# A change to a kernel

A Trainium2 kernel in Tile. Each change is traced through the code before it is run; then its result is given, and at the end why.

## The inputs

From the reference program:

~~~python
D_MODEL = 1024
BATCH = 1
SEQ = 1024
DEPTH = 1
POOL_WIDTH = D_MODEL // 2
POOL_WINDOWS = (2, 4, 8, 16)
N_POOL_GROUPS = len(POOL_WINDOWS)
POOL_GROUP = POOL_WIDTH // N_POOL_GROUPS
SSD_HEAD_DIM = 64
SSD_INNER = D_MODEL
SSD_HEADS = SSD_INNER // SSD_HEAD_DIM
SSD_GROUPS = 2
SSD_HPG = SSD_HEADS // SSD_GROUPS
SSD_STATE = 128
CONV_WIDTH = 4
CHUNK = 128
CONV_CH = SSD_INNER + 2 * SSD_GROUPS * SSD_STATE
MIX_WIDTH = POOL_WIDTH + SSD_INNER
OFF_POOL = 0
OFF_Z = OFF_POOL + POOL_WIDTH
OFF_XBC = OFF_Z + SSD_INNER
OFF_DT = OFF_XBC + CONV_CH
IN_WIDTH = OFF_DT + SSD_HEADS
D_FF = 4 * D_MODEL
N_MOD = 6
EPS = 1e-5
kernel_name = "hybrid_pool_ssd_adaln_block"
_drawn_inputs = setup_inputs
def setup_inputs(seed: int = 0) -> dict:
    key = jax.random.key(seed)
    ks = jax.random.split(key, 20)
    f32 = jnp.float32
    L = DEPTH
    x = jax.random.normal(ks[0], (BATCH, SEQ, D_MODEL), f32)
    c = jax.random.normal(ks[1], (BATCH, D_MODEL), f32)
    w_ada = jax.random.normal(ks[2], (L, D_MODEL, N_MOD * D_MODEL), f32) * D_MODEL ** -0.5
    b_ada = jax.random.normal(ks[3], (L, N_MOD * D_MODEL), f32) * 0.02
    g_mix = 1.0 + 0.02 * jax.random.normal(ks[4], (L, D_MODEL), f32)
    w_in = jax.random.normal(ks[5], (L, D_MODEL, IN_WIDTH), f32) * D_MODEL ** -0.5
    conv_w = jax.random.normal(ks[6], (L, CONV_WIDTH, CONV_CH), f32) * CONV_WIDTH ** -0.5
    conv_b = jax.random.normal(ks[7], (L, CONV_CH), f32) * 0.02
    dt0 = jnp.exp(jax.random.uniform(ks[8], (L, SSD_HEADS), f32, np.log(1e-3), np.log(1e-1)))
    dt_bias = dt0 + jnp.log(-jnp.expm1(-dt0))
    a_log = jnp.log(jax.random.uniform(ks[9], (L, SSD_HEADS), f32, 1.0, 16.0))
    d_skip = 1.0 + 0.1 * jax.random.normal(ks[10], (L, SSD_HEADS), f32)
    g_ssd = 1.0 + 0.02 * jax.random.normal(ks[11], (L, SSD_INNER), f32)
    w_pool = jax.random.normal(ks[12], (L, N_POOL_GROUPS, POOL_GROUP, POOL_GROUP), f32) * POOL_GROUP ** -0.5
    pool_scale = 1.0 + 0.1 * jax.random.normal(ks[13], (L, POOL_WIDTH), f32)
    w_out = jax.random.normal(ks[14], (L, MIX_WIDTH, D_MODEL), f32) * MIX_WIDTH ** -0.5
    g_mlp = 1.0 + 0.02 * jax.random.normal(ks[15], (L, D_MODEL), f32)
    w_up = jax.random.normal(ks[16], (L, D_MODEL, D_FF), f32) * D_MODEL ** -0.5
    w_down = jax.random.normal(ks[17], (L, D_FF, D_MODEL), f32) * D_FF ** -0.5
    g_final = 1.0 + 0.02 * jax.random.normal(ks[18], (D_MODEL,), f32)
    return {"x": x, "c": c, "w_ada": w_ada, "b_ada": b_ada, "g_mix": g_mix, "w_in": w_in,
            "conv_w": conv_w, "conv_b": conv_b, "dt_bias": dt_bias, "a_log": a_log,
            "d_skip": d_skip, "g_ssd": g_ssd, "w_pool": w_pool, "pool_scale": pool_scale,
            "w_out": w_out, "g_mlp": g_mlp, "w_up": w_up, "w_down": w_down, "g_final": g_final}
def setup_inputs(seed=0):
    import zlib
    import numpy as np
    out = dict(_drawn_inputs(seed))
    spreads = {}
    factors = {'g_mix': 4.339,
     'conv_b': 6.597,
     'd_skip': 200.0,
     'g_ssd': 18.032,
     'g_mlp': 11.399,
     'g_final': 23.919,
     'pool_scale': 2.974}
    for name, (base, spread) in spreads.items():
        noise = np.random.default_rng([zlib.crc32(name.encode()), seed]).standard_normal(out[name].shape)
        drawn = base * np.exp(spread * noise) if base else spread * noise
        out[name] = __import__('jax').numpy.asarray(drawn.astype(out[name].dtype))
    for name, factor in factors.items():
        out[name] = (out[name] * factor).astype(out[name].dtype)
    return out
~~~

## The kernel

This version passes the check below. Parts that the changes do not touch are left out, as marked.

~~~python
from collections import deque
from contextlib import ExitStack, contextmanager
import concourse.bass as bass
import concourse.tile as tile
from concourse import mybir
from concourse.masks import make_identity
from concourse._compat import with_exitstack
F32 = mybir.dt.float32
F32R = mybir.dt.float32r
BF16 = mybir.dt.bfloat16
AF = mybir.ActivationFunctionType
ALU = mybir.AluOpType
PSUM = bass.MemoryType.PSUM
DRAM = bass.MemoryType.DRAM
P = 128
S = 1024
D = 1024
NT = S // P
KD = D // P
H = 2
HW = 512
POOLW = 512
WINDOWS = (2, 4, 8, 16)
HEADS = 16
HD = 64
OFF_Z = POOLW
OFF_X = OFF_Z + D
OFF_B = OFF_X + D
OFF_C = OFF_B + 256
OFF_DT = OFF_C + 256
DFF = 4 * D
NFG = DFF // HW
EPS = 1e-5
UM = 544
WARM = 7
HEAD_OPS = 4
UH = ((), (0,), (1, 2), (3, 4), (5, 6, 7))
XK = 5
NPF = 2
XS = {5: (4,), 6: (5, 6), 7: (7,)}
WARM2 = 2
XWB = 1
Z0 = 240
DT1 = 20.0
DT2 = 6.0
FIN1 = 5.0
FIN2 = 8.0
N20 = 10.0
N21 = 13.0
G21 = 1.6
ACCB = 2
ZPT = (0, 0, 3)
ZPN = (2, 2, 2)
CONVD = 12.0
ZS = ((240, 512), (512, 768), (768, 1024))
@with_exitstack
def tile_hybrid_block(
    ctx: ExitStack,
    tc: tile.TileContext,
    x: bass.AP,
    c: bass.AP,
    w_ada: bass.AP,
    b_ada: bass.AP,
    g_mix: bass.AP,
    w_in: bass.AP,
    conv_w: bass.AP,
    conv_b: bass.AP,
    dt_bias: bass.AP,
    a_log: bass.AP,
    d_skip: bass.AP,
    g_ssd: bass.AP,
    w_pool: bass.AP,
    pool_scale: bass.AP,
    w_out: bass.AP,
    g_mlp: bass.AP,
    w_up: bass.AP,
    w_down: bass.AP,
    g_final: bass.AP,
    out: bass.AP,
):
    nc = tc.nc
    pe, act, dve, pool, sp = nc.tensor, nc.scalar, nc.vector, nc.gpsimd, nc.sync
    x_r = x[0].rearrange("(t p) d -> p t d", p=P)
    out_r = out.rearrange("(t p) d -> p t d", p=P)
    win_r = w_in[0].rearrange("(k p) e -> p k e", p=P)
    wada_r = w_ada[0].rearrange("(k p) e -> p k e", p=P)
# ... lines 87 to 90 left out
    def pinned(engines=(act, dve, pool, pe)):
        traced = nc.cur_bb.bb.instructions
        last = traced[-1]
        yield
        traced = nc.cur_bb.bb.instructions
        start = next(k for k in reversed(range(len(traced))) if traced[k] is last) + 1
        prev = {}
        for i in traced[start:]:
            if i.engine in [e.engine for e in engines]:
                if i.engine in prev:
                    tc.add_manual_dep(i, prev[i.engine].name, mybir.DependencyInfo(
                        mybir.DependencyClass.NoSync, mybir.DependencyReason.DATA), reason="order")
                prev[i.engine] = i
    def enter(stack, **kw):
        return stack.enter_context(tc.tile_pool(**kw))
# ... lines 106 to 109 left out
    tok = bigp.tile([P, NT, D], F32, name="tok")
    cum_d = dramp.tile([2 * NT, S], F32, name="cum_d")
    ypool_d = dramp.tile([4, P, S], F32, name="ypool_d")
    ident = const.tile([P, P], F32, name="ident")
    make_identity(nc, ident)
    def turn(dst, src):
        return pe.transpose(dst, src, ident)
    ones = const.tile([P, P], F32, name="ones")
    dve.memset(ones, 1.0)
    tri = const.tile([P, P], F32, name="tri")
    pool.affine_select(out=tri, in_=ones, pattern=[[1, P]], compare_op=ALU.is_ge,
                       fill=0.0, base=0, channel_multiplier=-1)
    mid = const.tile([P, P], F32, name="mid")
# ... lines 123 to 125 left out
    low = const.tile([P, P], F32, name="low")
    pool.affine_select(out=low, in_=ones, pattern=[[-1, P]], compare_op=ALU.is_ge,
                       fill=0.0, base=-1, channel_multiplier=1)
    inv = const.tile([P, 16], F32, name="inv")
    for i in range(16):
        pool.memset(inv[:, i:i + 1], 1.0 / (i + 1))
    pc = const.tile([P, 84], F32, name="pc")
    pw = const.tile([P, 60], F32, name="pw")
    dtb = const.tile([P, HEADS], F32, name="dtb")
    nea = const.tile([P, HEADS], F32, name="nea")
    dsk = const.tile([P, HEADS], F32, name="dsk")
    C_C, C_GMIX, C_BADA = 0, 8, 16
    C_GMLP, C_GSSD, C_PSC = 64, 72, 80
    cact = const.tile([P, KD], F32, name="cact")
    sc_m = const.tile([P, KD], F32, name="sc_m")
    sh_m = const.tile([P, KD], F32, name="sh_m")
    sc_f = const.tile([P, KD], F32, name="sc_f")
    sh_f = const.tile([P, KD], F32, name="sh_f")
    ssq = const.tile([P, 32], F32, name="ssq")
    rst = const.tile([P, 32], F32, name="rst")
    mhalf = const.tile([P, 8], F32, name="mhalf")
    dve.memset(mhalf, -0.5)
    def rsqrt_cols(a, b, width, eng=dve):
        m = ssq[:, a:b]
        if width:
            eng.tensor_scalar(out=m, in0=m, scalar1=1.0 / width, scalar2=EPS, op0=ALU.mult, op1=ALU.add)
        pool.tensor_tensor(out=rst[:, a:b], in0=m, in1=mhalf[:, :b - a], op=ALU.pow)
    ring = {}
    def unit(kn, ncol, parts, gate=None):
        n = kn * ncol
        rp, hp, w, rb, hb = ring["now"]
        raw = rp.tile([P, w], F32, name="raw", tag="raw" if w == UM else "raws", bufs=rb)
        rv = raw[:, :n].rearrange("p (k c) -> p k c", c=ncol)
        for c0, c1, src in parts:
            sp.dma_start(out=rv[:, :, c0:c1], in_=src)
        if gate is not None:
            dve.tensor_tensor(out=rv, in0=rv, in1=gate.unsqueeze(1).broadcast_to([P, kn, ncol]), op=ALU.mult)
        hi = hp.tile([P, w], F32R, name="hi", tag="hi", bufs=hb)
        lo = hp.tile([P, w], F32R, name="lo", tag="lo", bufs=hb)
# ... lines 165 to 172 left out
    def prefetch(n):
        while specs and len(ready) < n:
            kn, ncol, parts, gate = specs.popleft()
            ready.append(unit(kn, ncol, parts, gate() if gate is not None else None))
    def get(n, ahead):
        ks = []
        for _ in range(n):
            prefetch(1)
            ks.extend(ready.popleft())
        prefetch(ahead)
        return ks
# ... lines 184 to 186 left out
    def defer(us, fn):
        later.append((clock["t"] + us, fn))
    def flush(all_=False):
        due = [f for f in later if all_ or f[0] <= clock["t"] + 1e-6]
        for f in due:
            later.remove(f)
            f[1]()
    def step(us, n=0):
        clock["t"] += us
        flush()
        for _ in range(n):
            if side:
                side.popleft()()
    def mm3(ps, whi, wlo, a, first, last, weights_first=True):
        ahi, alo = a
        if weights_first:
            pe.matmul(ps, lhsT=whi, rhs=ahi, start=first, stop=False)
            pe.matmul(ps, lhsT=whi, rhs=alo, start=False, stop=False)
            pe.matmul(ps, lhsT=wlo, rhs=ahi, start=False, stop=last)
        else:
            pe.matmul(ps, lhsT=ahi, rhs=whi, start=first, stop=False)
            pe.matmul(ps, lhsT=ahi, rhs=wlo, start=False, stop=False)
            pe.matmul(ps, lhsT=alo, rhs=whi, start=False, stop=last)
    def square_sum(t, cols, dst, junk):
        n = cols.stop - cols.start
        act.activation(out=junk[:, :n], in_=tok[:, t, cols], func=AF.Square, accum_out=ssq[:, dst:dst + 1])
    def split_u(src, scol, bcol, tmp, on_act):
        u = actp.tile([P, 2, HW], F32R, name="u", tag="a")
        act.activation(out=u[:, 0, :], in_=src, func=AF.Identity, scale=scol, bias=bcol)
        if on_act:
            act.activation(out=tmp, in_=src, func=AF.Identity, scale=scol, bias=bcol)
        else:
            dve.tensor_scalar(out=tmp, in0=src, scalar1=scol, scalar2=bcol, op0=ALU.mult, op1=ALU.add)
        dve.tensor_tensor(out=u[:, 1, :], in0=tmp, in1=u[:, 0, :].bitcast(F32), op=ALU.subtract)
        return u
    def ada_reduce(view, accs_, n, ks=range(KD)):
        for k in ks:
            a = accs_[k % 2]
            if k < 2:
                dve.tensor_scalar(out=a, in0=view[:, k, :n], scalar1=cact[:, k:k + 1], scalar2=None, op0=ALU.mult)
            else:
                dve.scalar_tensor_tensor(out=a, in0=view[:, k, :n], scalar=cact[:, k:k + 1], in1=a,
                                         op0=ALU.mult, op1=ALU.add)
    uT = [[None] * H for _ in range(KD)]
    G0 = [(OFF_B, 8), (OFF_C, 10)] + [(OFF_X + P * i, i) for i in range(4)]
    G1 = [(OFF_B + P, 9), (OFF_C + P, 11)] + [(OFF_X + P * i, i) for i in range(4, 8)]
    def feat_specs(off):
        for i in range(2):
            specs.append((4, P, [(0, P, win_r[:, 4 * i:4 * i + 4, off:off + P])], None))
    for k in range(KD):
        specs.append((1, 768, [
            (0, P, win_r[:, k:k + 1, OFF_B:OFF_B + P]),
            (P, 2 * P, win_r[:, k:k + 1, OFF_C:OFF_C + P]),
            (2 * P, 6 * P, win_r[:, k:k + 1, OFF_X:OFF_X + 4 * P])], None))
    st = ExitStack()
    psp = enter(ctx, name="ps", bufs=8, space=PSUM)
    def bank():
        return psp.tile([P, HW], F32, name="bank", tag="bank")
# ... lines 245 to 247 left out
    pr0 = stp.tile([P, 256], F32, name="adaa", tag="adaa", bufs=4)[:, :P]
    pr1 = stp.tile([P, 256], F32, name="adaa", tag="adaa", bufs=4)[:, :P]
# ... lines 250 to 255 left out
    for t in range(4):
        sp.dma_start(out=tok[:, t, :], in_=x_r[:, t, :])
    warm = stp.tile([P, 1], F32, name="warm")
    act.activation(out=warm, in_=ones[:, 0:1], func=AF.Tanh)
    def params():
        pst = bank()
        turn(pst[:, 0:P], pr1[:, :])
        act.copy(pc[:, 64:84], pst[:, 64:84])
        act.mul(pw, pst[:, 0:60], 0.5)
    cth = stp.tile([P, KD], F32, name="cth")
    chf = stp.tile([P, KD], F32, name="chf")
    def utmp():
        return stp.tile([P, HW], F32, name="utmp", tag="utmp", bufs=2)
    def row_rs(t, eng=dve):
        square_sum(t, slice(0, D), t, utmp().bitcast(BF16))
        rsqrt_cols(t, t + 1, D, eng)
    def row_scale(t, on_act, cols=slice(0, D)):
        v = tok[:, t, cols]
        if on_act:
            act.activation(out=v, in_=v, func=AF.Copy, scale=rst[:, t:t + 1])
        else:
            dve.tensor_scalar(out=v, in0=v, scalar1=rst[:, t:t + 1], scalar2=None, op0=ALU.mult)
    warm_ps = bank()
    def busy(n):
        for _ in range(n):
            pe.matmul(warm_ps[:, 0:P], lhsT=ident, rhs=ones, start=True, stop=True)
    def transpose_x(k, h, ps):
        for i in range(4):
            turn(ps[:, i * P:(i + 1) * P], tok[:, 4 * h + i, k * P:(k + 1) * P])
    ada_w = {}
    def ada_load(k):
        t = stp.tile([P, KD, 256], F32, name="adaw", tag="adaw", bufs=3)
        n = 4 if k == 0 else 1
        w = KD // n
        for j in range(n):
            ks = slice(j * w, (j + 1) * w)
            for f in range(2):
                sp.dma_start(out=t[:, ks, f * P:(f + 1) * P], in_=wada_r[:, ks, f * D + k * P:f * D + (k + 1) * P])
        ada_w[k] = t
    ada_a = {}
    def ada_dve(k, ks=range(KD)):
        if ks.start == 0:
            ada_a[k] = [stp.tile([P, 256], F32, name="adaa", tag="adaa", bufs=4) for _ in range(2)]
        ada_reduce(ada_w[k], ada_a[k], 256, ks)
        if ks.stop == KD:
            dve.tensor_tensor(out=ada_a[k][0], in0=ada_a[k][0], in1=ada_a[k][1], op=ALU.add)
    def ada_pe(k):
        ps = bank()
        pa, pb = ps[:, 0:1], ps[:, 1:2]
        for f, p_ in enumerate((pa, pb)):
            pe.matmul(p_, lhsT=ada_a[k][0][:, f * P:(f + 1) * P], rhs=ones[:, 0:1], start=True, stop=True)
        ada_cols(k, pa, pb)
    def ada_cols(k, pa, pb):
        dve.tensor_tensor(out=sh_m[:, k:k + 1], in0=pa, in1=pc[:, C_BADA + k:C_BADA + k + 1], op=ALU.add)
        dve.scalar_tensor_tensor(out=sc_m[:, k:k + 1], in0=pb,
                                 scalar=pc[:, C_BADA + 8 + k:C_BADA + 9 + k],
                                 in1=pc[:, C_GMIX + k:C_GMIX + k + 1], op0=ALU.add, op1=ALU.mult)
    def ada_u(k):
        uT[k][0] = split_u(stage.pop(k), sc_m[:, k:k + 1], sh_m[:, k:k + 1], utmp(), False)
    stage = {}
    def stage_x(k):
        ps = bank()
        transpose_x(k, 0, ps)
        stage[k] = stp.tile([P, HW], F32, name="stage", tag="stage", bufs=4)
        act.copy(stage[k], ps)
    ring["now"] = (stp, stp, 768, 2, 2)
    kw = []
    with pinned((act, dve, pool, pe)):
        row_rs(0)
        row_scale(0, False)
        row_rs(1)
        pst = bank()
        turn(pst[:, 0:P], pr0[:, :])
        busy(WARM)
        dve.tensor_copy(out=pc[:, 0:64], in_=pst[:, 0:64])
        dve.tensor_scalar(out=chf, in0=pc[:, 0:8], scalar1=0.5, scalar2=None, op0=ALU.mult)
        row_scale(1, False)
        row_rs(2)
        act.activation(out=cth, in_=pc[:, 0:8], func=AF.Tanh, scale=0.5)
        dve.scalar_tensor_tensor(out=cact, in0=cth, scalar=1.0, in1=chf, op0=ALU.add, op1=ALU.mult)
        for j in (8, 32):
            sl = pc[:, C_BADA + j:C_BADA + j + 8]
            dve.tensor_scalar(out=sl, in0=sl, scalar1=1.0, scalar2=None, op0=ALU.add)
        row_scale(2, False, slice(0, HW))
        row_rs(3)
        row_scale(2, True, slice(HW, D))
        spec = specs.popleft()
        raw0 = stp.tile([P, 768], F32, name="raw", tag="raws", bufs=2)
        for c0, c1, src in spec[2]:
            sp.dma_start(out=raw0[:, c0:c1].unsqueeze(1), in_=src)
        ada_load(0)
        acc = [stp.tile([P, 256], F32, name="adaa", tag="adaa", bufs=4)[:, :P] for _ in range(2)]
        hi0 = stp.tile([P, 768], F32R, name="hi", tag="hi", bufs=2)
        lo0 = stp.tile([P, 768], F32R, name="lo", tag="lo", bufs=2)
        def dve_f0(ks):
            for k in ks:
                a = acc[k % 2]
                src = ada_w[0][:, k, 0:P]
                if k < 2:
                    dve.tensor_scalar(out=a, in0=src, scalar1=cact[:, k:k + 1], scalar2=None, op0=ALU.mult)
                else:
                    dve.scalar_tensor_tensor(out=a, in0=src, scalar=cact[:, k:k + 1], in1=a,
                                             op0=ALU.mult, op1=ALU.add)
        pa, pb = bank()[:, 0:1], bank()[:, 0:1]
        def pe_f1(ks):
            for k in ks:
                pe.matmul(pb, lhsT=ada_w[0][:, k, P:2 * P], rhs=cact[:, k:k + 1], start=k == 0, stop=k == KD - 1)
        act.copy(hi0, raw0)
        dve_f0(range(2))
        row_scale(3, False, slice(0, HW))
        row_scale(3, True, slice(HW, D))
        dve_f0(range(2, KD))
        dve.tensor_tensor(out=acc[0], in0=acc[0], in1=acc[1], op=ALU.add)
# ... lines 369 to 379 left out
        kw.append([(hi0, lo0)])
        ada_load(1)
        pool.dma_start(out=pr1[0:48, :], in_=conv_w[0].rearrange("k (r p) -> (k r) p", p=P))
        pool.dma_start(out=pr1[48:60, :], in_=rows(conv_b))
        pool.dma_start(out=pr1[64:72, :], in_=rows(g_mlp))
        pool.dma_start(out=pr1[72:80, :], in_=rows(g_ssd))
        pool.dma_start(out=pr1[80:84, :], in_=rows(pool_scale))
        pool.dma_start(out=dtb, in_=dt_bias.broadcast_to([P, HEADS]))
        pool.dma_start(out=nea, in_=a_log.broadcast_to([P, HEADS]))
        pool.dma_start(out=dsk, in_=d_skip.broadcast_to([P, HEADS]))
    ring["pool_lo"] = True
    kw.append(get(1, 0))
    accs = [bank() for _ in range(6)]
    for k in range(KD):
        if k + 2 < KD:
            ada_load(k + 2)
        if k == 0:
            ada_dve(1)
        whi, wlo = kw[k][0]
        u = uT[k][0]
        for f in range(6):
            if f == 1 and k + 2 < KD:
                stage_x(k + 2)
            if f == (5 if k == 0 else 2) and k + 1 < KD:
                cut = HEAD_OPS if k else 0
                with pinned((dve,)):
                    if cut and k + 2 < KD:
                        ada_dve(k + 2, range(cut))
                    ada_pe(k + 1)
                    ada_u(k + 1)
                    if k + 2 < KD:
                        ada_dve(k + 2, range(cut, KD))
            fs = slice(f * P, (f + 1) * P)
            mm3(accs[f], whi[:, fs], wlo[:, fs], (u[:, 0, :], u[:, 1, :]), k == 0, k == KD - 1)
        if k == 1:
            params()
        if k + 2 < KD:
            kw.append(get(1, 0))
        if k == 5:
            ring["now"] = (unitm, unitm, UM, 4, 6)
            ring["pool_lo"] = False
            for i in range(4):
                specs.append((2, 256, [
                    (0, Z0, win_r[:, 2 * i:2 * i + 2, OFF_Z:OFF_Z + Z0]),
                    (Z0, 256, win_r[:, 2 * i:2 * i + 2, OFF_DT:OFF_DT + HEADS])], None))
            feat_specs(G1[0][0])
        if k == XK:
            prefetch(NPF)
            for t in range(4, 8):
                sp.dma_start(out=tok[:, t, :], in_=x_r[:, t, :])
        for t in XS.get(k, ()):
            row_rs(t, pool)
            if t < 6:
                pool.tensor_tensor(out=tok[:, t, :], in0=tok[:, t, :], in1=rst[:, t:t + 1].broadcast_to([P, D]),
                                   op=ALU.mult)
            else:
# ... lines 436 to 443 left out
    for a, b in ZS:
        for i in range(4):
            specs.append((2, b - a, [(0, b - a, win_r[:, 2 * i:2 * i + 2, OFF_Z + a:OFF_Z + b])], None))
    mx = ExitStack()
    mp = enter(mx, name="mix", bufs=1)
    carry = {ct: mp.tile([P, 4], F32, name=f"carry{ct}") for _, ct in G0}
    z0s = mp.tile([P, NT, Z0], F32, name="z0s")
    dtr = mp.tile([P, NT, HEADS], F32, name="dtr")
    da = mp.tile([P, NT, HEADS], F32, name="da")
    ncum = mp.tile([P, P], F32, name="ncum")
    ea = mp.tile([P, P], F32, name="ea")
    cdec = mp.tile([P, P], F32, name="cdec")
    wdt = mp.tile([P, P], F32, name="wdt")
    dt = mp.tile([P, P], F32, name="dt")
    BC = {}
    def conv_half(ct, h, ps):
        cr = mp.tile([P, 528], F32, name="craw", tag="craw", bufs=2)
        act.copy(cr[:, 3:3 + HW], ps)
        if h == 0:
            pool.memset(cr[:, 0:3], 0.0)
            if ct not in carry:
                carry[ct] = mp.tile([P, 4], F32, name="car", tag="car", bufs=2)
# ... lines 466 to 468 left out
        v = mp.tile([P, 528], F32, name="cv", tag="cv", bufs=3)[:, :HW]
        act.activation(out=v, in_=cr[:, 0:HW], func=AF.Identity, scale=pw[:, ct:ct + 1],
                       bias=pw[:, 48 + ct:49 + ct])
        for k in range(1, 4):
            dve.scalar_tensor_tensor(out=v, in0=cr[:, k:k + HW], scalar=pw[:, 12 * k + ct:12 * k + ct + 1],
                                     in1=v, op0=ALU.mult, op1=ALU.add)
        th = cr[:, 0:HW]
        act.activation(out=th, in_=v, func=AF.Tanh)
        if ct >= 8:
            if ct not in BC:
                nm = "bt" if ct < 10 else "ct"
                BC[ct] = mp.tile([P, S], F32, name=nm, tag=nm, bufs=2)
            dve.scalar_tensor_tensor(out=BC[ct][:, h * HW:(h + 1) * HW], in0=th, scalar=1.0, in1=v,
                                     op0=ALU.add, op1=ALU.mult)
        else:
            dve.scalar_tensor_tensor(out=v, in0=th, scalar=1.0, in1=v, op0=ALU.add, op1=ALU.mult)
            def tr():
                px = bank()
                for i in range(4):
                    turn(px[:, i * P:(i + 1) * P], v[:, i * P:(i + 1) * P])
                act.copy(tok[:, 4 * h:4 * h + 4, ct * P:(ct + 1) * P], px.rearrange("p (t d) -> p t d", d=P))
            defer(CONVD, tr)
    def tok_mm(ps, t, ks):
        h, i = divmod(t, 4)
        for k in range(KD):
            whi, wlo = ks[k]
            u = uT[k][h]
            mm3(ps, whi, wlo, (u[:, 0, i * P:(i + 1) * P], u[:, 1, i * P:(i + 1) * P]), k == 0, k == KD - 1, False)
    def z0_tok(t, ks):
        ps = bank()
        tok_mm(ps[:, :256], t, ks)
        dve.tensor_tensor(out=dtr[:, t, :], in0=ps[:, Z0:256], in1=dtb, op=ALU.add)
        th = accp.tile([P, 272], F32, name="zt", tag="zt", bufs=2)
        act.activation(out=th[:, :Z0], in_=ps[:, :Z0], func=AF.Tanh, scale=0.5)
        dve.scalar_tensor_tensor(out=z0s[:, t, :], in0=th[:, :Z0], scalar=1.0, in1=ps[:, :Z0],
                                 op0=ALU.add, op1=ALU.mult)
    def feat(ks, h):
        ps = bank()
        for k in range(KD):
            whi, wlo = ks[k]
            a = uT[k][h]
            mm3(ps, whi, wlo, (a[:, 0, :], a[:, 1, :]), k == 0, k == KD - 1)
        return ps
    def u_half1(k):
        ps = bank()
        transpose_x(k, 1, ps)
        tmp = mp.tile([P, 528], F32, name="cv", tag="cv", bufs=3)[:, :HW]
        uT[k][1] = split_u(ps, sc_m[:, k:k + 1], sh_m[:, k:k + 1], tmp, k % 2 == 0)
    zu = get(4, 0)
    for t in range(4):
# ... lines 519 to 536 left out
    ax, e_, s_, cumt = (mp.tile([P, HW], F32, name="dec", tag="dec", bufs=4)[:, :P] for _ in range(4))
    xf = dtr.rearrange("p t h -> p (t h)")
    daf = da.rearrange("p t h -> p (t h)")
    tc.keep_in_program_order(act.activation(out=nea, in_=nea, func=AF.Exp))
    dve.scalar_tensor_tensor(out=ax, in0=xf, scalar=-1.0, in1=xf, op0=ALU.mult, op1=ALU.max)
    act.activation(out=e_, in_=ax, func=AF.Exp, scale=-1.0)
    dve.tensor_scalar(out=ax, in0=e_, scalar1=2.0, scalar2=None, op0=ALU.add)
    dve.reciprocal(out=ax, in_=ax)
    dve.tensor_tensor(out=s_, in0=e_, in1=ax, op=ALU.mult)
    dve.tensor_tensor(out=e_, in0=s_, in1=s_, op=ALU.mult)
    dve.tensor_scalar(out=ax, in0=e_, scalar1=1.0 / 19, scalar2=None, op0=ALU.mult)
    for i in range(17, 1, -2):
        dve.scalar_tensor_tensor(out=ax, in0=ax, scalar=1.0 / i, in1=e_, op0=ALU.add, op1=ALU.mult)
    dve.scalar_tensor_tensor(out=ax, in0=ax, scalar=1.0, in1=s_, op0=ALU.add, op1=ALU.mult)
    dve.tensor_scalar(out=e_, in0=xf, scalar1=0.0, scalar2=None, op0=ALU.max)
    dve.scalar_tensor_tensor(out=dt, in0=ax, scalar=2.0, in1=e_, op0=ALU.mult, op1=ALU.add)
    dve.scalar_tensor_tensor(out=da, in0=dt.rearrange("p (t h) -> p t h", h=HEADS), scalar=-1.0,
                             in1=nea.unsqueeze(1).broadcast_to([P, NT, HEADS]), op0=ALU.mult, op1=ALU.mult)
    def dt_pe():
        pt = bank()
        pe.matmul(pt[:, :P], lhsT=daf, rhs=mid, start=True, stop=True)
        act.copy(cumt, pt[:, :P])
        sp.dma_start(out=cum_d.rearrange("a (h l) -> (a h) l", l=P), in_=cumt)
        for w_, dst in ((tri, ea), (low, wdt), (ones, cdec)):
            pa = bank()
            pe.matmul(pa[:, :P], lhsT=w_, rhs=daf, start=True, stop=True)
            act.activation(out=dst, in_=pa[:, :P], func=AF.Exp)
        dve.tensor_tensor(out=wdt, in0=wdt, in1=dt, op=ALU.mult)
        defer(DT2, dt_turn)
    def dt_turn():
        pc_ = bank()
        turn(pc_[:, :P], cumt)
        act.mul(ncum, pc_[:, :P], -1.0)
# ... lines 570 to 572 left out
    def hbc(t, c_, g, n):
        a = c_ * HEADS + g * 8
        return t[:, a:a + 8].unsqueeze(2).broadcast_to([P, 8, n])
    Rs = {}
    def ssd_r(g, c_):
        a = c_ * HEADS + g * 8
        R = mp.tile([P, 8, P], F32, name="R", tag="R", bufs=2)
        sp.dma_start(out=R.rearrange("p h l -> p (h l)"),
                     in_=cum_d[a // 8:a // 8 + 1, :].broadcast_to([P, S]))
        pool.affine_select(out=R, in_=R, pattern=[[0, 8], [1, P]], compare_op=ALU.is_ge, fill=-1e38, base=0,
                           channel_multiplier=-1)
        Rs[(g, c_)] = R
    def ssd_x(g, c_):
        gs = slice(g * 512, (g + 1) * 512)
        xs = tok[:, c_, gs].rearrange("p (h d) -> p h d", d=HD)
        xdt = mp.tile([P, HW], F32, name="xdt", tag="xdt", bufs=2)
        dve.tensor_tensor(out=xdt.rearrange("p (h d) -> p h d", d=HD), in0=xs, in1=hbc(dt, c_, g, HD), op=ALU.mult)
        xw = None
        if c_ < NT - 1:
            xw = mp.tile([P, HW], F32, name="xw", tag="xw", bufs=XWB)
# ... lines 593 to 597 left out
    def ssd_a(g, c_):
        B, C = BC[8 + g], BC[10 + g]
# ... lines 600 to 604 left out
        R = Rs.pop((g, c_))
        for b in range(2):
            dec = mp.tile([P, HW], F32, name="dec", tag="dec", bufs=4)
# ... lines 608 to 615 left out
        if c_ < NT - 1:
            pb = bank()
            turn(pb[:, :P], B[:, cs])
            btok = mp.tile([P, P], F32, name="btok", tag="btok", bufs=2)
            act.copy(btok, pb[:, :P])
        live[(g, c_)] = (Ms, xdt, xw, btok)
    def ssd_b(g, c_):
        Ms, xdt, xw, btok = live.pop((g, c_))
        C = BC[10 + g]
# ... lines 625 to 629 left out
        py = bank()
# ... lines 631 to 633 left out
        if c_ < NT - 1:
            pst_ = bank()
            pe.matmul(pst_, lhsT=btok, rhs=xw, start=True, stop=True)
            if c_ == 0:
                states[g] = mp.tile([P, HW], F32, name="state", tag="state", bufs=1)
# ... lines 639 to 644 left out
        if c_ > 0:
            y1 = mp.tile([P, HW], F32, name="y1", tag="y1", bufs=1)
# ... lines 647 to 652 left out
    def queue_ssd(g):
        ssd_r(g, 0)
        for c_ in range(NT):
            def one(c_=c_):
                ssd_a(g, c_)
                if c_ + 1 < NT:
                    ssd_r(g, c_ + 1)
                if c_ > 0:
                    ssd_b(g, c_ - 1)
            side.append(one)
        side.append(lambda: ssd_b(g, NT - 1))
# ... lines 664 to 669 left out
        ks = get(2, 3)
# ... lines 671 to 676 left out
    def pool_half(gi, h, ps, prev):
        w = WINDOWS[gi]
        cr = mp.tile([P, 528], F32, name="craw", tag="craw", bufs=2)
# ... lines 680 to 685 left out
        while d < w:
            nx = mp.tile([P, 528], F32, name="psum", tag="cv", bufs=3)
# ... lines 688 to 690 left out
        pt = mp.tile([P, 528], F32, name="pp", tag="cv", bufs=3)[:, :HW]
# ... lines 692 to 697 left out
        if h == 0:
            wps[gi] = mp.tile([P, P], F32, name="wp", tag="wp", bufs=1)
            sp.dma_start(out=wps[gi], in_=w_pool[0, gi])
        def fin():
            yo = mp.tile([P, HW], F32, name="yo", tag="y1", bufs=1)
            pp = bank()
            pe.matmul(pp, lhsT=wps[gi], rhs=pt, start=True, stop=True)
            act.activation(out=yo, in_=pp, func=AF.Copy, scale=pc[:, C_PSC + gi:C_PSC + gi + 1])
            sp.dma_start(out=ypool_d[gi, :, h * HW:(h + 1) * HW], in_=yo)
# ... lines 707 to 710 left out
        ks = get(2, 3)
# ... lines 712 to 718 left out
    def ada_chunk(kind, q, dst):
        acc = {}
        lo = (kind * 2 + q) * HW
        def load(k):
            raw = unitm.tile([P, UM], F32, name="raw", tag="raw", bufs=4)[:, :HW]
            sp.dma_start(out=raw, in_=wada_r[:, k, lo:lo + HW])
            return lambda: work(k, raw)
        def work(k, raw):
            if k == 0:
                acc[0] = accp.tile([P, HW], F32, name="acc", tag="acc", bufs=ACCB)
                dve.tensor_scalar(out=acc[0], in0=raw, scalar1=cact[:, 0:1], scalar2=None, op0=ALU.mult)
            else:
                dve.scalar_tensor_tensor(out=acc[0], in0=raw, scalar=cact[:, k:k + 1], in1=acc[0],
                                         op0=ALU.mult, op1=ALU.add)
            if k == KD - 1:
                defer(FIN2 if kind in (2, 5) and q == 1 else FIN1, fin)
# ... lines 735 to 751 left out
    def ada_tick(n):
        todo = list(ada_n)
        ada_n.clear()
        for _ in range(n):
            if ada_q:
                ada_n.append(ada_q.popleft()())
        for f in todo:
            f()
    def z_tok(si, t, ks):
        a, b = ZS[si]
        n = b - a
        ps = bank()
        tok_mm(ps[:, :n], t, ks)
        th = accp.tile([P, 272], F32, name="zt", tag="zt", bufs=2)
        act.activation(out=th[:, :n], in_=ps[:, :n], func=AF.Tanh, scale=0.5)
        sz = accp.tile([P, 272], F32, name="sz", tag="sz", bufs=2)
        dve.scalar_tensor_tensor(out=sz[:, :n], in0=th[:, :n], scalar=1.0, in1=ps[:, :n],
                                 op0=ALU.add, op1=ALU.mult)
        dve.scalar_tensor_tensor(out=tok[:, t, a:b], in0=tok[:, t, a:b], scalar=0.5, in1=sz[:, :n],
                                 op0=ALU.mult, op1=ALU.mult)
        if si != 1:
            g = 0 if si == 0 else 1
            square_sum(t, slice(g * 512, (g + 1) * 512), g * 8 + t,
                       accp.tile([P, 272], F32, name="zt", tag="zt", bufs=2).bitcast(BF16))
    def norm_y(g, ts):
        rsqrt_cols(g * 8 + ts[0], g * 8 + ts[-1] + 1, 512)
        for t in ts:
            yv = tok[:, t, g * 512:(g + 1) * 512]
            act.activation(out=yv, in_=yv, func=AF.Copy, scale=rst[:, g * 8 + t:g * 8 + t + 1])
    def ymix(h, p, js):
        sl = []
        for j in js:
            px = bank()
            for i in range(4):
                turn(px[:, i * P:(i + 1) * P], tok[:, 4 * h + i, j * P:(j + 1) * P])
            s_ = p.tile([P, 2, HW], F32R, name="ym", tag="a")
            gcol = pc[:, C_GSSD + j:C_GSSD + j + 1]
            act.activation(out=s_[:, 0, :], in_=px, func=AF.Copy, scale=gcol)
            dve.scalar_tensor_tensor(out=s_[:, 1, :], in0=px, scalar=gcol, in1=s_[:, 0, :].bitcast(F32),
                                     op0=ALU.mult, op1=ALU.subtract)
# ... lines 792 to 797 left out
    for si in range(3):
        if si == 2:
# ... lines 800 to 806 left out
            gm = lp.tile([P, D], F32, name="gm", tag="gm")
            gf = lp.tile([P, D], F32, name="gf")
            sp.dma_start(out=gm, in_=b_ada[:, 2 * D:3 * D].broadcast_to([P, D]))
            sp.dma_start(out=gf, in_=b_ada[:, 5 * D:6 * D].broadcast_to([P, D]))
            for q in range(2):
                ada_chunk(2, q, gm)
            for h in range(2):
                for n in range(2):
                    for kk in list(range(4, 12)) + list(range(4)):
                        specs.append((1, HW, [(0, HW, wout_r[:, kk:kk + 1, n * HW:(n + 1) * HW])], None))
        ks = get(4, 0)
        for t in range(NT):
            z_tok(si, t, ks)
            if t == ZPT[si]:
                prefetch(ZPN[si])
            step(2.6, 1)
            ada_tick(2)
            if si == 0 and t == NT - 1:
                norm_y(0, list(range(8)))
            if si == 2 and t in (3, 7):
                norm_y(1, list(range(t - 3, t + 1)))
            if si == 2 and t >= 4:
                ym[0] += ymix(0, actp, (2 * (t - 4), 2 * (t - 4) + 1))
    def pool_reload(h, p, gis):
        for gi in gis:
            raw = unitm.tile([P, UM], F32, name="raw", tag="raw", bufs=4)[:, :HW]
            sp.dma_start(out=raw, in_=ypool_d[gi, :, h * HW:(h + 1) * HW])
            s_ = p.tile([P, 2, HW], F32R, name="ym", tag="a")
            act.copy(s_[:, 0, :], raw)
            dve.tensor_tensor(out=s_[:, 1, :], in0=raw, in1=s_[:, 0, :].bitcast(F32), op=ALU.subtract)
            ym[h].append(s_)
    u2 = [[None] * H for _ in range(KD)]
    def gemm2(h):
        for n in range(2):
            pss = [bank() for _ in range(4)]
            ns = slice(n * HW, (n + 1) * HW)
            for q in range(12):
                whi, wlo = get(1, 3)[0]
                a = ym[h][q]
                for i in range(4):
                    mm3(pss[i], whi, wlo, (a[:, 0, i * P:(i + 1) * P], a[:, 1, i * P:(i + 1) * P]),
                        q == 0, q == 11, False)
                    if q == 11:
                        t = 4 * h + i
                        tmp = lp.tile([P, HW], F32, name="tmp", tag="tmp", bufs=2)
                        dve.tensor_tensor(out=tmp, in0=pss[i], in1=gm[:, ns], op=ALU.mult)
                        pool.tensor_tensor(out=tok[:, t, ns], in0=tok[:, t, ns], in1=tmp, op=ALU.add)
                step(2.6)
                yield n, q
    def reload_x(h, ts):
        for t in ts:
            t += 4 * h
            sp.dma_start(out=tok[:, t, :], in_=x_r[:, t, :])
    def norm2(h, gap):
        xs_ = []
        for t in range(4 * h, 4 * h + 4):
            square_sum(t, slice(0, D), 16 + t, lp.tile([P, HW], F32, name="tmp", tag="tmp", bufs=2).bitcast(BF16))
        rsqrt_cols(16 + 4 * h, 20 + 4 * h, D)
        for t in range(4 * h, 4 * h + 4):
            xn = fp.tile([P, D], F32, name="xn", tag="a")
            if t % 2:
                act.activation(out=xn, in_=tok[:, t, :], func=AF.Copy, scale=rst[:, 16 + t:17 + t])
            else:
                dve.tensor_scalar(out=xn, in0=tok[:, t, :], scalar1=rst[:, 16 + t:17 + t], scalar2=None, op0=ALU.mult)
            xs_.append(xn)
        def one(k):
            px = bank()
            for i in range(4):
                turn(px[:, i * P:(i + 1) * P], xs_[i][:, k * P:(k + 1) * P])
            tmp = lp.tile([P, HW], F32, name="tmp", tag="tmp", bufs=2)
            u2[k][h] = split_u(px, sc_f[:, k:k + 1], sh_f[:, k:k + 1], tmp, k % 2 == 0)
        for k in range(KD):
            defer((N20 if h == 0 else N21) + gap * k, lambda k=k: one(k))
    prefetch(2)
    for n, q in gemm2(0):
        ada_tick(2)
        if n == 0 and 1 <= q < 5:
            pool_reload(0, fp, (q - 1,))
            reload_x(0, (q - 1,))
# ... lines 886 to 893 left out
    for fg in range(NFG):
        for rep in range(2 if fg == 0 else 1):
            for j in range(4):
                o = fg * HW + j * P
                for i in range(2):
                    specs.append((4, P, [(0, P, wup_r[:, 4 * i:4 * i + 4, o:o + P])], None))
        for n in range(2):
            for k in range(4):
                specs.append((1, HW, [(0, HW, wdn_r[:, fg * 4 + k:fg * 4 + k + 1, n * HW:(n + 1) * HW])],
                              lambda n=n: gf[:, n * HW:(n + 1) * HW]))
    for n, q in gemm2(1):
        ada_tick(1)
        if n == 0 and q == 0:
            norm2(0, 2.6)
        if n == 0 and q < 4:
            reload_x(1, (q,))
    flush(True)
    while ada_q or ada_n:
        ada_tick(1)
        flush(True)
    gfin = lp.tile([P, D], F32, name="gfin", tag="gm")
    sp.dma_start(out=gfin, in_=g_final.unsqueeze(0).broadcast_to([P, D]))
    norm2(1, G21)
    def up(ks, h):
        ps = bank()
        for k in range(KD):
            whi, wlo = ks[k]
            a = u2[k][h]
            mm3(ps, whi, wlo, (a[:, 0, :], a[:, 1, :]), k == 0, k == KD - 1)
        fr = lp.tile([P, HW], F32, name="tmp", tag="tmp", bufs=2)
        act.activation(out=fr, in_=ps, func=AF.Relu)
        dve.tensor_tensor(out=fr, in0=fr, in1=fr, op=ALU.mult)
        f_ = fp.tile([P, 2, HW], F32R, name="f", tag="a")
        act.copy(f_[:, 0, :], fr)
        dve.tensor_tensor(out=f_[:, 1, :], in0=fr, in1=f_[:, 0, :].bitcast(F32), op=ALU.subtract)
        return f_
    def down(fs, ks, t, n):
        h, i = divmod(t, 4)
        ps = bank()
        for k in range(4):
            whi, wlo = ks[k]
            a = fs[k][h]
            mm3(ps, whi, wlo, (a[:, 0, i * P:(i + 1) * P], a[:, 1, i * P:(i + 1) * P]), k == 0, k == 3, False)
        v = tok[:, t, n * HW:(n + 1) * HW]
        dve.tensor_tensor(out=v, in0=v, in1=ps, op=ALU.add)
    for fg in range(NFG):
        fs = [[None] * H for _ in range(4)]
        if fg == 0:
            for h in range(2):
                if h:
                    flush(True)
                for j in range(4):
                    fs[j][h] = up(get(2, 2), h)
                    step(5.2)
        else:
            for j in range(4):
                ks = get(2, 3 if j < 3 else 4)
                for h in range(2):
                    fs[j][h] = up(ks, h)
        if fg < NFG - 1:
            for n in range(2):
                ks = get(4, 0)
                for t in range(NT):
                    down(fs, ks, t, n)
                    if t == 0:
                        prefetch(2)
        else:
            ks = get(4, 0)
            ks2 = get(2, 0)
            outs = []
            def half(t, n):
                junk = lp.tile([P, HW], F32, name="tmp", tag="tmp", bufs=2)
                ns = slice(n * HW, (n + 1) * HW)
                act.activation(out=junk, in_=tok[:, t, ns], func=AF.Square,
                               accum_out=ssq[:, (24 if n else 0) + t:(25 if n else 1) + t])
                dve.tensor_tensor(out=outs[t][:, ns], in0=tok[:, t, ns], in1=gfin[:, ns], op=ALU.mult)
            for t in range(NT):
                outs.append(actp.tile([P, D], F32, name="o", tag="a"))
                down(fs, ks, t, 0)
                half(t, 0)
            ks2 += get(2, 0)
            dve.tensor_scalar(out=ssq[:, 0:NT], in0=ssq[:, 0:NT], scalar1=1.0 / D, scalar2=EPS,
                              op0=ALU.mult, op1=ALU.add)
            for t in range(NT):
                down(fs, ks2, t, 1)
                half(t, 1)
                m = ssq[:, 24 + t:25 + t]
                dve.scalar_tensor_tensor(out=m, in0=m, scalar=1.0 / D, in1=ssq[:, t:t + 1], op0=ALU.mult, op1=ALU.add)
                rsqrt_cols(24 + t, 25 + t, 0)
                o, rs = outs[t], rst[:, 24 + t:25 + t]
                if t < NT - 1:
                    act.activation(out=o, in_=o, func=AF.Copy, scale=rs)
                    sp.dma_start(out=out_r[:, t, :], in_=o)
                else:
                    act.activation(out=o[:, :HW], in_=o[:, :HW], func=AF.Copy, scale=rs)
                    dve.tensor_scalar(out=o[:, HW:], in0=o[:, HW:], scalar1=rs, scalar2=None, op0=ALU.mult)
                    sp.dma_start(out=out_r[:, t, HW:], in_=o[:, HW:])
                    act.dma_start(out=out_r[:, t, :HW], in_=o[:, :HW])
_INS = ['x', 'c', 'w_ada', 'b_ada', 'g_mix', 'w_in', 'conv_w', 'conv_b', 'dt_bias', 'a_log', 'd_skip', 'g_ssd',
        'w_pool', 'pool_scale', 'w_out', 'g_mlp', 'w_up', 'w_down', 'g_final']
_OUTS = [((1024, 1024), 'float32')]
def kernel(**inputs):
    import numpy as _np
    import concourse.bacc as _bacc
    import concourse.tile as _tile
    from concourse import mybir as _mybir
    from concourse.bass_utils import run_bass_kernel_spmd as _run
    nc = _bacc.Bacc("TRN2", target_bir_lowering=False, num_devices=1)
    arrays, args = {}, []
    for name in _INS:
        a = _np.ascontiguousarray(inputs[name])
        arrays[f"in_{name}_dram"] = a
        args.append(nc.dram_tensor(f"in_{name}_dram", a.shape, _mybir.dt.from_np(a.dtype), kind="ExternalInput").ap())
    for i, (shape, dtype) in enumerate(_OUTS):
        dt = _mybir.dt.from_np(_np.dtype(dtype))
        args.append(nc.dram_tensor(f"out_{i}_dram", shape, dt, kind="ExternalOutput").ap())
    with _tile.TileContext(nc) as tc:
        tile_hybrid_block(tc, *args)
    r = _run(nc, [arrays], core_ids=[0])
# ... lines 1013 to 1015 left out
~~~

## The check

Each version is built for the chip and then run in the instruction-level simulator with its race detector on. The run must end, and the outputs must be finite and agree with the reference within bounds. A version can fail by a data race, a semaphore race, a deadlock, NaN or inf, wrong values, a read of memory that it has not written, or a refusal by the build. The simulator fills memory that was never written with NaN and refuses most reads of bytes that still belong to an earlier tile. Tile gives a tile its slot at its first write; tiles of one tag take their slots in the order in which the code first writes them, while other ready work may be reordered; a deadlock over slots is found when the kernel is built.

## Change 1, to the kernel above

~~~diff
--- before.py
+++ after.py
@@ -35,7 +35,7 @@
 WARM = 7
 HEAD_OPS = 4
 UH = ((), (0,), (1, 2), (3, 4), (5, 6, 7))
-XK = 5
+XK = 6
 NPF = 2
 XS = {5: (4,), 6: (5, 6), 7: (7,)}
 WARM2 = 2
@@ -46,7 +46,10 @@
 FIN1 = 5.0
 FIN2 = 8.0
 N20 = 10.0
-N21 = 13.0
+SX0 = 1
+SX = 1
+PK = 2
+N21 = 15.6
 G21 = 1.6
 ACCB = 2
 ZPT = (0, 0, 3)
@@ -398,7 +401,7 @@
         whi, wlo = kw[k][0]
         u = uT[k][0]
         for f in range(6):
-            if f == 1 and k + 2 < KD:
+            if f == (SX0 if k < 2 else SX) and k + 2 < KD:
                 stage_x(k + 2)
             if f == (5 if k == 0 else 2) and k + 1 < KD:
                 cut = HEAD_OPS if k else 0
@@ -411,7 +414,7 @@
                         ada_dve(k + 2, range(cut, KD))
             fs = slice(f * P, (f + 1) * P)
             mm3(accs[f], whi[:, fs], wlo[:, fs], (u[:, 0, :], u[:, 1, :]), k == 0, k == KD - 1)
-        if k == 1:
+        if k == PK:
             params()
         if k + 2 < KD:
             kw.append(get(1, 0))
~~~

### Trace

1. The hunks, in order.
   - `XK = 6` (was 5) moves the block under `if k == XK:`: `prefetch(NPF)` on the `unitm` ring, and four DMAs into `tok[:, 4..7, :]`.
   - New `SX0 = 1`, `SX = 1`, `PK = 2`; `N21` goes from 13.0 to 15.6 (deferral times of `norm2(1)`).
   - The `stage_x` test becomes `f == (SX0 if k < 2 else SX)`: tag `stage` and one PSUM bank.
   - `params()` runs at `k == PK`: it reads `pr1` (tag `adaa`, 4 slots) and writes `pc[:, 64:84]` and `pw`.

2. `XK`: who writes `tok[:, 4, :]` before its first read? The early load is `for t in range(4): sp.dma_start(out=tok[:, t, :], in_=x_r[:, t, :])`, so it covers t = 0..3. The printed writer of t = 4..7 is the loop `for t in range(4, 8)` under `if k == XK:`. The reader is `for t in XS.get(k, ())`, and the diff leaves `XS = {5: (4,), 6: (5, 6), 7: (7,)}` alone.
   - k = 0..4: neither block runs.
   - k = 5: `k == XK` is false, so no load is traced. `XS.get(5)` is `(4,)`. `row_rs(4, pool)` calls `square_sum(4, slice(0, 1024), 4, ...)`, an ACT Square over `tok[:, 4, :]` accumulating into `ssq[:, 4:5]`. Then `pool.tensor_tensor(out=tok[:, 4, :], in0=tok[:, 4, :], ...)` reads and writes the same row.
   - k = 6: the DMAs for t = 4..7 are traced, then t = 5 and 6 are processed after their loads.
   - k = 7: t = 7 is processed after its load.

   So row 4 is read one trip before its load.

3. Could Tile reorder the load ahead of that read? Dependencies follow trace order. The k = 6 DMA into `tok[:, 4, :]` overwrites bytes that the k = 5 Square reads and the k = 5 multiply writes, so the DMA waits for them. The order is therefore fixed: read first, load second.

4. Could something else have written `tok[:, 4, :]` by then? The deferred `act.copy(tok[:, 4 * h:4 * h + 4, ...])` belongs to `conv_half`, called after this loop. `row_scale` touches t = 0..3 in the head. `reload_x` belongs to the `gemm2` phase. The tile has its slot already through rows 0..3, so row 4 is memory inside a live tile that holds the NaN fill. The Square reads 128 x 1024 unwritten elements. No printed line closes the suspicion.

5. What follows if the read were let through? `ssq[:, 4:5]` and `rst[:, 4:5]` become NaN, and the multiply stores NaN in row 4. At k = 6 the DMA replaces row 4 with raw x, and no later `XS` entry scales t = 4. `transpose_x(k, 1, ps)` would then use an unnormalised token block: wrong values, finite in that row. This consequence comes later than the read itself.

6. The prefetch half of `XK`: at k = 5 `kw.append(get(1, 0))` runs before `ring["now"] = (unitm, ...)`, and supplies `kw[7]`. At k = 6 `k + 2 < KD` is 8 < 8, false. `prefetch(2)` then takes the first two of the specs appended at k = 5, whose order is unchanged, and `zu = get(4, 0)` later takes those two and the next two. This closes on `ready.popleft()`.

7. `SX0` and `SX`: both are 1, so the test is `f == 1` for every k. No schedule change.

8. `PK = 2`: does holding `pr1` for another trip starve tag `adaa`? At k = 2, f = 2, `ada_dve(4, range(4))` wants two slots. Live are `pr1` and `ada_a[3][0]`; `ada_a[3][1]` was last read by the closing add at `ks.stop == KD`, and `ada_a[2]` was last read by `ada_pe(2)` at k = 1. Two slots are free. The columns written, `pc[:, 64:84]` and `pw`, are first read in printed code after the k loop (`conv_half` reads `pw`); the `ada_cols` reads for k = 0..7 end at column 16 + 8 + 7 = 31 and `C_GMIX` ends at 15. This closes.

9. `N21 = 15.6`: `one(k)` is due at 15.6 + 1.6k past `norm2(1)`, the last at 26.8. Steps of 5.2 reach 15.6 on the third `up`, where k = 0 is due, and 20.8 on the fourth, where k = 1..3 (17.2, 18.8, 20.4) are due. The rest run in `flush(True)` at `if h:`, before `up(..., 1)` reads `u2[k][1]`. List order is preserved, so this closes.

10. Weighing: one fault is certain on every schedule, the k = 5 Square over `tok[:, 4, :]` before its load. NaN on the way and the missing normalisation of token block 4 are its consequences. The forecast is a failure by a read of memory never written.

Verdict before the run: it reads memory that it has not written, or goes out of bounds (chance of passing: 2 in 100).

### Result

The version read memory that it had not written, or went out of bounds.

~~~text
RuntimeError: Attempt to read data for sbuf tensor tok_66 (id: 6) accessed memory that's uninitialized
~~~

## Trying a fix

Step 2 of the trace found this fault. The message's `tok_66` is the tile `tok`, whose row 4 is squared under `XS` at k = 5, ahead of the load under `XK = 6`. The `XS` entry for row 4 has to move to trip 6; the later load then stays as the change wants.

~~~diff
--- before.py
+++ after.py
@@ -38,5 +38,5 @@
 XK = 6
 NPF = 2
-XS = {5: (4,), 6: (5, 6), 7: (7,)}
+XS = {6: (4, 5, 6), 7: (7,)}
 WARM2 = 2
 XWB = 1
~~~

Rows 4, 5 and 6 are now squared and scaled after their loads at k = 6, and row 7 at k = 7, so every row is written before it is read and each is normalised once. The two `utmp` slots rotate through three squares without holding each other. The remaining risk lies in the left-out lines after the `else:` and in the changed order around the later `params()`; both look small. Chance of passing: 90 in 100.

The patched version passed the check.

The run confirms that loading rows 4 to 7 before `XS` uses them is enough; the patched version was not run on a chip. The patch cures the fault and keeps `XK = 6`. It gives up the work on row 4 at trip 5, so rows 4, 5 and 6 all fall on trip 6. Restoring `XK = 5` would also mend it, but would take back that line. `PK = 2` and `N21 = 15.6` passed together with the patch.

## Why change 1 failed

Tile takes dependencies from the traced order, so a load traced after a read of the same bytes waits for that read and cannot supply it. Before the change, the `if k == XK:` block stood ahead of the `XS` loop on trip 5, so row 4 was loaded, then squared, then scaled.

A chip would be harmed (not run). It would square stale bytes, then the trip-6 DMA would replace the scaled row with raw x.

The trace in hindsight. The forecast was right. Step 2 decided it by running `XK` and `XS` together, and step 3 rightly excluded a rescue by reordering. Recounted: step 9's deferrals run from 15.6 to 26.8, with k = 0 due at 15.6 and k = 1 to 3 by 20.8. Steps 7 to 9 cleared `SX0`, `SX`, `PK` and `N21`; the patched version keeps all four values and passed, which agrees with those steps but tests none of them alone. Step 4 rests on printed writers while some lines of the head are left out; the message settles that doubt.

To carry over. When a constant moves a load to another loop trip, list the first trip on which each loaded row is used, here by reading `XS` beside `XK`, and check that the load is still traced before it.
